# A change to a kernel

A Trainium2 kernel in Tile. Each change is traced through the code before it is run; then its result is given, and at the end why.

## The inputs

From the reference program:

~~~python
D_MODEL = 1024
BATCH = 1
SEQ = 2048
DEPTH = 1
CTX_LEN = 256
GRID_W = 64
MIX_WIDTH = 2 * D_MODEL
CONV_WIDTH = MIX_WIDTH // 2
SSM_WIDTH = MIX_WIDTH - CONV_WIDTH
CONV_TAPS = 31
CONV_PAD = CONV_TAPS // 2
SSM_GROUP = 16
SSM_GROUPS = SSM_WIDTH // SSM_GROUP
SSM_STATE = 64
DT_MIN = 1e-3
DT_MAX = 1e-1
EPS = 1e-6
IN_COLS = 3 * CONV_WIDTH + 2 * SSM_WIDTH
SPLITS = (CONV_WIDTH, 2 * CONV_WIDTH, 3 * CONV_WIDTH, 3 * CONV_WIDTH + SSM_WIDTH)
U_START = 3 * CONV_WIDTH
kernel_name = 'hybrid_conformer_s5_prefix_dit_layer'
_first_inputs = setup_inputs
_narrow_inputs = setup_inputs
~~~

The reference program's inputs, by name, type and shape:

~~~text
x: float32 [1, 2048, 1024]
c: float32 [1, 1024]
ctx: float32 [1, 256, 1024]
c_ctx: float32 [1024]
norm_g: float32 [1, 1024]
w_ada: float32 [1, 1024, 3072]
b_ada: float32 [1, 3072]
w_in: float32 [1, 1024, 5120]
conv_dw: float32 [1, 31, 1024]
conv_db: float32 [1, 1024]
conv_ln_g: float32 [1, 1024]
conv_ln_b: float32 [1, 1024]
ssm_a_re: float32 [1, 2, 64, 64]
ssm_a_im: float32 [1, 2, 64, 64]
ssm_log_dt: float32 [1, 2, 64]
ssm_b_re: float32 [1, 2, 64, 64, 16]
ssm_b_im: float32 [1, 2, 64, 64, 16]
ssm_c_re: float32 [1, 2, 64, 16, 64]
ssm_c_im: float32 [1, 2, 64, 16, 64]
ssm_d: float32 [1, 1024]
ssm_glu_w: float32 [1, 1024, 1024]
ssm_glu_b: float32 [1, 1024]
w_out: float32 [1, 2048, 1024]
final_g: float32 [1024]
~~~

## The kernel

This version passes the check below. Parts that the changes do not touch are left out, as marked.

~~~python
import math
from contextlib import ExitStack
import concourse.bass as bass
import concourse.tile as tile
from concourse import mybir
F32 = mybir.dt.float32
F32R = mybir.dt.float32r
I32 = mybir.dt.int32
AF = mybir.ActivationFunctionType
ALU = mybir.AluOpType
MUL, ADD, SUB = ALU.mult, ALU.add, ALU.subtract
P = 128
D = 1024
SEQ = 2048
CTX = 256
T = 8
NC_ = SEQ // T
NX = CTX // T
NCOL = NC_ + NX
KT = D // P
NB = SEQ // 512
GR = 64
GH = 16
TAPS = 31
PAD = TAPS // 2
GRIDW = 64
ROWS = SEQ // GRIDW
EPS = 1e-6
LN_QUARTER = ((), (0, 5, 8, 10), (0, 4, 7, 9), (0, 4, 7, 9))
H_LAST = (0, 2, 1, 3)
EARLY = 5
U_BEHIND = (1, 2, 4, 5, 6)
RATE = 4.8
GATES_AHEAD = 2
X_AT = (0, 3, 7, 9)
SQ_H = (0, 1)
MAGIC = 12582912.0
TWO_PI = 2.0 * math.pi
S_C, S_NG, S_BA, S_DW, S_DB, S_LG, S_LB, S_GB, S_D = 0, 16, 24, 48, 296, 304, 312, 320, 328
S_W = 344
C_ID, C_INV, C_POS, C_MASK, C_HPI, C_32, C_MAG = 0, 128, 256, 544, 560, 561, 562
C_W = 564
def _rsqrt(nc, pool, v, n, tag):
    it = pool.tile([P, n], I32, tag=f"{tag}i", name=f"{tag}i")
    y = pool.tile([P, n], I32, tag=f"{tag}y", name=f"{tag}y")
    p = pool.tile([P, n], F32, tag=f"{tag}p", name=f"{tag}p")
    nc.vector.tensor_scalar(it, v.bitcast(I32), 1, None, op0=ALU.logical_shift_right)
    nc.vector.tensor_scalar(y, it, -1.0, 1597463007.0, op0=MUL, op1=ADD)
    yf = y.bitcast(F32)
    for _ in range(3):
        nc.vector.scalar_tensor_tensor(p, yf, -0.5, yf, op0=MUL, op1=MUL)
        nc.vector.tensor_tensor(p, p, v, op=MUL)
        nc.vector.scalar_tensor_tensor(yf, p, 1.5, yf, op0=ADD, op1=MUL)
    return yf
class K:
    pass
def build(ctx: ExitStack, tc: tile.TileContext, ins: dict, out: bass.AP):
    nc = tc.nc
    DR = bass.MemoryType.DRAM
    PS = bass.MemoryType.PSUM
    const = ctx.enter_context(tc.tile_pool(name="const", bufs=1))
    dram = ctx.enter_context(tc.tile_pool(name="dram", bufs=1, space=DR))
    wp = ctx.enter_context(tc.tile_pool(name="wp", bufs=2))
    stage = ctx.enter_context(tc.tile_pool(name="stage", bufs=3))
    mm = ctx.enter_context(tc.tile_pool(name="mm", bufs=3, space=PS))
    parstack = ExitStack()
    par = parstack.enter_context(tc.tile_pool(name="par", bufs=1))
    u_d = [dram.tile([P, SEQ], F32, name=f"u_d{i}") for i in range(KT)]
    uc_d = [dram.tile([P, CTX], F32, name=f"uc_d{i}") for i in range(KT)]
    y_d = [dram.tile([P, SEQ], F32, name=f"y_d{i}") for i in range(KT)]
    sg_d = [dram.tile([P, SEQ], F32, name=f"sg_d{i}") for i in range(KT)]
    cg_d = [dram.tile([P, SEQ], F32, name=f"cg_d{i}") for i in range(KT)]
    cv_d = [dram.tile([P, SEQ], F32, name=f"cv_d{i}") for i in range(KT)]
    toe_d = [dram.tile([P, 240], F32, name=f"toe_d{i}") for i in range(GR // 4)]
    f_d = [dram.tile([P, 2, 4, P], F32, name=f"f_d{i}") for i in range(GR // 4)]
    gate_d = dram.tile([2, D], F32, name="gate_d")
    mix_d = [dram.tile([4, P, 16, P], F32, name=f"mix_d{i}") for i in range(NB)]
    cst = const.tile([P, C_W], F32, name="cst")
    nc.sync.dma_start(cst, ins["consts"])
    sml = const.tile([P, S_W], F32, name="sml")
# ... lines 81 to 86 left out
    lre = par.tile([P, GR, T], F32, name="lre")
    lim = par.tile([P, GR, T], F32, name="lim")
    mag8, frq, frh, frl, kbr, kbi = (par.tile([P, GR], F32, name=n)
                                     for n in ("mag8", "frq", "frh", "frl", "kbr", "kbi"))
    ada = const.tile([P, 16, 2], F32, name="ada")
    ga = const.tile([P, KT, 2], F32, name="ga")
# ... lines 93 to 97 left out
    def mm3(ps, wh, wl, rh, rl, first, end, link=False):
        i = nc.tensor.matmul(ps, wh, rh, start=first, stop=False)
        if (first or link) and last[0] is not None:
            tc.add_manual_dep(i.ins, last[0].ins.name, mybir.DependencyInfo(
                mybir.DependencyClass.NoSync, mybir.DependencyReason.DATA), reason="order")
        nc.tensor.matmul(ps, wh, rl, start=False, stop=False)
        last[0] = nc.tensor.matmul(ps, wl, rh, start=False, stop=end)
    hh, xraw = {}, {}
    vstack, tstack, xstack, hstack, pstack = (ExitStack() for _ in range(5))
    vp = vstack.enter_context(tc.tile_pool(name="vp", bufs=2))
    tp = tstack.enter_context(tc.tile_pool(name="toe", bufs=1))
    xbp = xstack.enter_context(tc.tile_pool(name="xb", bufs=2))
    hpool = {}
    for nb in (0, 1, 3):
        hpool[nb] = hstack.enter_context(tc.tile_pool(name=f"h{nb}", bufs=1, side="right"))
    tstack2 = ExitStack()
    gpp = tstack2.enter_context(tc.tile_pool(name="gpp", bufs=1, space=PS))
    nps = pstack.enter_context(tc.tile_pool(name="nps", bufs=2, space=PS))
    order = [None]
    def inorder(i):
        if order[0] is not None:
            tc.add_manual_dep(i.ins, order[0].ins.name, mybir.DependencyInfo(
                mybir.DependencyClass.NoSync, mybir.DependencyReason.DATA), reason="order")
        order[0] = i
    def load_x(nb):
        for k in range(KT):
            if nb == 2:
                xt = hpool[3].tile([P, 512], F32, tag=f"s{k}", name="xt")
            elif k < 7:
                xt = hpool[nb].tile([P, 512], F32, tag=f"s{8 + k}", name="xt")
            else:
                xt = xbp.tile([P, 512], F32, tag="x", bufs=6, name="xt")
            inorder(nc.sync.dma_start(xt, ins["x_t"][k * P:(k + 1) * P, nb * 512:(nb + 1) * 512]))
            xraw[k, nb] = xt
    def diag(rs, nt):
        dg = stage.tile([P, nt, P], F32, tag="sa", name="dg")
        st(dg, ident.unsqueeze(1).to_broadcast([P, nt, P]), float(D), rs.unsqueeze(2).to_broadcast([P, nt, P]),
           op0=MUL, op1=MUL)
        return dg
    def squares(xts, n, nb=None):
        if nb not in (2, 3):
            ss = nps.tile([P, n], F32, tag="ss", bufs=1, name="ss")
        for k in range(KT):
            if nb in SQ_H:
                sq = hpool[nb].tile([P, n], F32, tag=f"s{k}", name="sq")
            elif nb is not None and k == 0:
                sq = stage.tile([P, n], F32, tag="sa", name="sqa")
            else:
                sq = xbp.tile([P, n], F32, tag="sq", name="sq")
            act(sq, xts[k], AF.Square)
            if nb not in (2, 3):
                q = k % 4
                nc.tensor.matmul(ss[32 * q:32 * q + 32], inv[:, 0:32], sq, start=(k < 4), stop=(k >= 4),
                                 skip_group_check=True)
            elif k == 0:
                sc, one = sq, inv[:, 0:1]
            else:
                pt(sc, sc, sq, op=ADD)
        if nb not in (2, 3):
            sc, one = stage.tile([P, n], F32, tag="sa", name="ssc"), cst[:, C_32:C_32 + 1]
            act(sc, ss, AF.Copy)
        return sc, one
    def rms(tag, sums, n):
        nt = n // P
        sc, one = sums
        tm = nps.tile([P, nt], F32, tag="misc", bufs=1, name="sst")
        for i in range(nt):
            nc.tensor.matmul(tm[:, i:i + 1], sc[:, i * P:(i + 1) * P], one, start=True, stop=True)
        v = const.tile([P, nt], F32, tag="nv" + tag, name="nv")
        vs(v, tm, EPS, None, op0=ADD)
        rs = _rsqrt(nc, const, v, nt, "nr" + tag)
        rb = nps.tile([P, n], F32, tag="rb", name="rb")
        dg = diag(rs, nt)
        for i in range(nt):
            nc.tensor.matmul(rb[:, i * P:(i + 1) * P], inv, dg[:, i], start=True, stop=True)
        return rb
    def modulate(xts, rb, n, which, part_of):
        for k in range(KT):
            hi, lo = part_of(k)
            sh_ = ada[:, k, which:which + 1]
            st(xts[k], xts[k], ga[:, k, which:which + 1], rb, op0=MUL, op1=MUL)
            act(hi, xts[k], AF.Identity, bias=sh_)
            st(lo, xts[k], sh_, hi.bitcast(F32), op0=ADD, op1=SUB)
    def xs_of(nb):
        return [xraw[k, nb] for k in range(KT)]
    def part_of(nb):
        def f(k):
            hh[k, nb] = (hpool[nb].tile([P, 512], F32R, tag=f"s{2 * k}", name="hi"),
                         hpool[nb].tile([P, 512], F32R, tag=f"s{2 * k + 1}", name="lo"))
            return hh[k, nb]
        return f
    def weights(src, pool=wp, tag=""):
        raw = wp.tile([P, KT, P], F32, tag="wraw", bufs=1, name="wraw")
        nc.sync.dma_start(raw, src)
        return split(raw, pool, tag)
    def split(raw, pool=wp, tag=""):
        hi = pool.tile([P, KT, P], F32R, tag=f"whi{tag}", name="whi")
        lo = pool.tile([P, KT, P], F32R, tag=f"wlo{tag}", name="wlo")
        act(hi, raw, AF.Copy)
        pt(lo, raw, hi.bitcast(F32), op=SUB)
        return hi, lo
    def project(w, rhs, nb, ks=range(KT), ps=None):
        if ps is None:
            ps = mm.tile([P, 512], F32, tag="mm", name="ps")
        for k in ks:
            rh, rl = rhs[k, nb]
            mm3(ps, w[0][:, k], w[1][:, k], rh, rl, k == 0, k == KT - 1, k == ks[0])
        return ps
    def chain(m):
        tc.add_manual_dep(m.ins, last[0].ins.name, mybir.DependencyInfo(
            mybir.DependencyClass.NoSync, mybir.DependencyReason.DATA), reason="order")
    def w_in(ct):
        return weights(ins["w_in"][ct])
    late = K()
    def both(first, held, then):
        yield from first
        while held:
            yield glu(*held.pop())
        yield from then
    dlast = [None]
    def dv(i):
        if dlast[0] is not None:
            tc.add_manual_dep(i.ins, dlast[0].ins.name, mybir.DependencyInfo(
                mybir.DependencyClass.NoSync, mybir.DependencyReason.DATA), reason="order")
        dlast[0] = i
    def conv_tile(ct):
        v = vp.tile([P, SEQ], F32, tag="v", name="v")
        if ct < KT // 2:
            vq = v.rearrange("p (e c a) -> p a e c", e=2, a=T // 2)
            half = [v.rearrange("p (e r m) -> p e r m", e=2, m=GRIDW // 2)[:, e] for e in range(2)]
        else:
            vq = v.rearrange("p (c a e) -> p a e c", e=2, a=T // 2)
            half = [v.rearrange("p (m e w) -> p e m w", e=2, w=GRIDW)[:, e] for e in range(2)]
        return v, vq, half
    def glu_gate(vq, ps, nb):
        act(vq[:, nb], ps.rearrange("p (j c) -> p j c", j=2), AF.Sigmoid)
    def glu(vq, ps, nb):
        return vt(vq[:, nb], ps.rearrange("p (j c) -> p j c", j=2), vq[:, nb], op=MUL)
    def taps(ct, v, half):
        row = ct < KT // 2
        kw = sml[:, S_DW + TAPS * ct:S_DW + TAPS * (ct + 1)]
        M = GRIDW // 2 if row else ROWS // 2
        shp = [P, ROWS, M] if row else [P, M, GRIDW]
        q_shp = [P, ROWS, M + 1] if row else [P, M + 1, GRIDW]
        def at(t_, lo, hi):
            return t_[:, :, lo:hi] if row else t_[:, lo:hi, :]
        S_ = late.fir.tile(shp, F32, tag="S", name="fS")
        p_ = late.fps.tile(shp, F32, tag="P", name="fP")
        q_ = late.fir.tile(q_shp, F32, tag="Q", name="fQ")
        r_ = late.fps.tile(shp, F32, tag="R", name="fR")
        tap = (lambda j: kw[:, 2 * j + 15:2 * j + 16], lambda j: kw[:, 2 * j + 14:2 * j + 15],
               lambda j: comb[:, ct, j + 7:j + 8])
        act(p_, half[0], AF.Identity, scale=tap[0](0), bias=db[:, 0, ct:ct + 1])
        act(at(q_, 1, M + 1), half[1], AF.Copy, scale=tap[1](0))
        nc.gpsimd.memset(at(q_, 0, 1), 0.0)
        yield vt(S_, half[0], half[1], op=ADD)
        late.fr = act(r_, S_, AF.Identity, scale=tap[2](0), bias=db[:, 1, ct:ct + 1])
        todo = [(n, acc, src, o, j) for n, (acc, src, js, o) in enumerate((
            (p_, half[0], range(-7, 8), 0), (q_, half[1], range(-7, 9), 1), (r_, S_, range(-7, 9), 0)))
            for j in sorted(js, key=abs)[1:]]
        rank = {}
        for x in todo:
            rank.setdefault(x[0], []).append(x)
        for i in range(15):
            for n in range(3):
                if i < len(rank[n]):
                    n, acc, src, o, j = rank[n][i]
                    lo_, hi_ = max(-o, -j), min(M, M - j)
                    yield st(at(acc, lo_ + o, hi_ + o), at(src, lo_ + j, hi_ + j), tap[n](j),
                             at(acc, lo_ + o, hi_ + o), op0=MUL, op1=ADD)
        if row:
            y = [v.rearrange("p (a e r b) -> p e r b a", a=T // 2, e=2, r=ROWS)[:, e] for e in range(2)]
            tk = [t_.rearrange("p r (b a) -> p r b a", a=T // 2) for t_ in (p_, r_, S_)]
            qk = [q_[:, :, i:i + M].rearrange("p r (b a) -> p r b a", a=T // 2) for i in range(2)]
        else:
            y = [v.rearrange("p (j m e b) -> p e m b j", j=T, m=M, e=2)[:, e] for e in range(2)]
            tk = [t_.rearrange("p m (b j) -> p m b j", j=T) for t_ in (p_, r_, S_)]
            qk = [q_[:, i:i + M, :].rearrange("p m (b j) -> p m b j", j=T) for i in range(2)]
        yield vt(y[0], tk[0], qk[0], op=ADD)
        yield vt(S_, p_, at(q_, 1, M + 1), op=ADD)
        yield vt(y[1], tk[1], tk[2], op=SUB)
        nc.sync.dma_start(cv_d[ct], v)
    def b_load(q):
        bq = late.fir.tile([P, 2, 16, GH], F32, tag="bq", name="bq")
        for i, nm in enumerate(("b_re", "b_im")):
            nc.sync.dma_start(bq[:, i], ins[nm][:, 16 * q:16 * q + 16, :])
        return bq
    def bbar(q, bq):
        g_ = slice(16 * q, 16 * q + 16)
        shp = [P, 16, GH]
        bb = late.fir.tile([P, 33, GH], F32, tag="bb", name="bb")
        tb = stage.tile(shp, F32, tag="sa", name="tb")
        bbr, bbn = bb[:, 0:16], bb[:, 16:32]
        nc.gpsimd.memset(bb[:, 32], 0.0)
        a, b = (t_[:, g_].unsqueeze(2).to_broadcast(shp) for t_ in (br, bi))
        dv(vt(bbr, bq[:, 0], a, op=MUL))
        dv(vt(tb, bq[:, 1], b, op=MUL))
        dv(vt(bbr, bbr, tb, op=SUB))
        dv(vt(bbn, bq[:, 0], b, op=MUL))
        dv(vt(tb, bq[:, 1], a, op=MUL))
        dv(st(bbn, bbn, -1.0, tb, op0=MUL, op1=SUB))
        return bb
    def toeplitz():
        for b4 in range(GR // 4):
            g0 = 4 * b4
            cc = late.fir.tile([P, 2, 4, GH], F32, tag="cc", bufs=2, name="cc")
            for i, nm in enumerate(("c_re", "c_im")):
                nc.sync.dma_start(cc[:, i], ins[nm][:, g0:g0 + 4, :])
            if b4 % 4 == 0:
                bq = b_load(b4 // 4)
            fs, sums = [], []
            for h in range(2):
                ff = tp.tile([P, 2, 2, T, GH], F32, tag="ff", bufs=2, name="ff")
                shp = [P, 2, T, GH]
                g_ = slice(g0 + 2 * h, g0 + 2 * h + 2)
                cr, ci = (cc[:, i, 2 * h:2 * h + 2].unsqueeze(2).to_broadcast(shp) for i in range(2))
                lr_, li_ = (l[:, g_].unsqueeze(3).to_broadcast(shp) for l in (lre, lim))
                for i, (p, q, op) in enumerate(((lr_, li_, SUB), (li_, lr_, ADD))):
                    pp = late.fir.tile(shp, F32, tag="pp", bufs=4, name="pp")
                    pt(ff[:, i], cr, p, op=MUL)
                    pt(pp, ci, q, op=MUL)
                    sums.append((ff[:, i], pp, op))
                fs.append(ff)
            yield
            if b4 % 4 == 0:
                bb = bbar(b4 // 4, bq)
            yield
            for f_, pp, op in sums:
                dv(vt(f_, f_, pp, op=op))
            for h in range(2):
                nc.sync.dma_start(f_d[b4][:, :, 2 * h:2 * h + 2], fs[h].rearrange("p i g j h -> p i g (j h)"))
            yield
            tz = gpp.tile([P, 512], F32, tag="g", name="tz")[:, 0:2 * P].rearrange("p (d q) -> p d q", d=2)
            first = True
            for d in range(2):
                for i in range(2):
                    for pr, par in ((0, 0), (0, 1), (1, 0), (1, 1)):
                        sl = slice(64 * par, 64 * par + 64)
                        q4, n = 2 * pr + par, 16 * i + 4 * (b4 % 4) + 2 * pr + d
                        m = nc.tensor.matmul(tz[32 * q4:32 * q4 + 32, d],
                                             bb[sl, n:n + 2, :].rearrange("p g h -> p (g h)"),
                                             fs[pr][sl, i, d].rearrange("p j h -> p (j h)"),
                                             start=(i == 0), stop=(i == 1), skip_group_check=True)
                        if first:
                            chain(m)
                        first = False
            last[0] = m
            yield
            tzs = late.fir.tile([P, 240], F32, tag="tzs", name="tzs")
            act(tzs[:, 0:128], tz[:, 1], AF.Copy)
            act(tzs[:, 128:240], tz[:, 0, 16:128], AF.Copy)
            dv(vt(tzs[:, 112:128], tzs[:, 112:128], tz[:, 0, 0:16], op=ADD))
            dv(st(tzs[:, 112:128], mask, sml[:, S_D + b4:S_D + b4 + 1], tzs[:, 112:128], op0=MUL, op1=ADD))
            nc.sync.dma_start(toe_d[b4], tzs)
    def scan_in(ct, w, nbs):
        for nb in nbs:
            ps = project(w, hh, nb)
            us = stage.tile([P, 512], F32, tag="sa", name="us")
            act(us.rearrange("p (j c) -> p j c", j=2)[:, ::-1], ps.rearrange("p (j c) -> p j c", j=2), AF.Copy)
            nc.sync.dma_start(u_d[ct][:, (NB - 1 - nb) * 512:(NB - nb) * 512], us)
    def scan_in_ctx(ct, w):
        ps = mm.tile([P, CTX], F32, tag="mm", name="psc")
        for k in range(KT):
            mm3(ps, w[0][:, k], w[1][:, k], late.hch[:, k], late.hcl[:, k], k == 0, k == KT - 1)
        us = late.sp.tile([P, CTX], F32, tag="usc", bufs=4, name="usc")
        act(us.rearrange("p (j c) -> p j c", j=T)[:, ::-1], ps.rearrange("p (j c) -> p j c", j=T), AF.Copy)
        nc.sync.dma_start(uc_d[ct], us)
    gates = [(16 + ct, cg_d[ct]) for ct in range(KT)] + [(32 + ct, sg_d[ct]) for ct in range(KT)]
    def gate_tile(w, dst, nbs):
        for nb in nbs:
            ps = project(w, hh, nb)
            gs = stage.tile([P, 512], F32, tag="sa", name="gs")
            act(gs, ps, AF.Silu)
            nc.sync.dma_start(dst[:, nb * 512:(nb + 1) * 512], gs)
    def gate_tiles():
        for ct, dst in gates[:-2]:
            w = w_in(ct)
            for nb in range(NB):
                yield gate_tile(w, dst, (nb,))
        ws = [w_in(ct) for ct, _ in gates[-2:]]
        for nb in H_LAST:
            for w, (_, dst) in zip(ws, gates[-2:]):
                yield gate_tile(w, dst, (nb,))
    with tc.tile_pool(name="wa", bufs=4, side="right") as wap, \
            tc.tile_pool(name="st", bufs=1, side="right") as sp:
        are = sp.tile([P, GR], F32, name="are")
        aim = sp.tile([P, GR], F32, name="aim")
        ldt = sp.tile([P, GR], F32, name="ldt")
        inorder(nc.sync.dma_start(are, ins["a_re"]))
        inorder(nc.sync.dma_start(aim, ins["a_im"]))
        for d in range(2):
            inorder(nc.sync.dma_start(ldt[64 * d:64 * d + 64], ins["log_dt"][d:d + 1, :].broadcast_to([64, GR])))
        cxs = []
        for i in range(4):
            cr = xbp.tile([P, 2, CTX], F32, tag="x", bufs=6, name="cr")
# ... lines 393 to 395 left out
        for h in (1, 0):
            for k in range(KT):
                for c in range(2):
                    wa = hpool[3 if h else 1].tile([P, 512], F32, tag=f"s{2 * k + c}", name="wa")
# ... lines 400 to 403 left out
        for i, ct in enumerate([*range(24, 32), 8, 0, 24]):
            wa = wap.tile([P, KT, P], F32, tag="wa", name="wuc")
# ... lines 406 to 410 left out
        late.sp = sp
        sil = sp.tile([P, KT, 32], F32, name="sil")
# ... lines 413 to 415 left out
        def sm(dt=F32, tag=None):
            cnt[0] += 1
            return sp.tile([P, GR], dt, tag=tag or f"sm{cnt[0]}", name=f"sm{cnt[0]}")
# ... lines 419 to 440 left out
        vt(xr, are, dt_, op=MUL)
# ... lines 442 to 477 left out
        IH = 1.2734375
        IL = T / TWO_PI - IH
# ... lines 480 to 498 left out
        br = tp.tile([P, GR], F32, name="br")
        bi = tp.tile([P, GR], F32, name="bi")
        vt(den, are, are, op=MUL)
# ... lines 502 to 504 left out
        vt(br, lr1, are, op=MUL)
# ... lines 506 to 508 left out
        vt(bi, li, are, op=MUL)
# ... lines 510 to 527 left out
        for h in (1, 0):
            adps = (nps if h else mm).tile([P, 512], F32, tag="misc" if h else "mm", bufs=1 if h else 3, name="adps")
            for k in range(KT):
                for c in range(2):
                    nc.tensor.matmul(adps[32 * c:32 * c + 32], sil[:, k], was[h, k, c],
                                     start=(k == 0), stop=(k == KT - 1), skip_group_check=True)
            adc = stage.tile([64, 512], F32, tag="sa", name="adc")
            act(adc, adps[0:64], AF.Copy)
            adt = nps.tile([P, 4, 64], F32, tag="misc", bufs=1, name="adt")
# ... lines 537 to 546 left out
        late.hch = vp.tile([P, KT, CTX], F32R, tag="v", name="hch")
        late.hcl = vp.tile([P, KT, CTX], F32R, tag="v", name="hcl")
        modulate(cxs, rbc, CTX, 1, lambda k: (late.hch[:, k], late.hcl[:, k]))
        rbs = {0: rms("x", sums, 512)}
        def ctx_in(cts):
            for ct in cts:
                scan_in_ctx(ct, w0 if ct == 0 else split(uws[ct]))
        def modulated(nb):
            modulate(xs_of(nb), rbs[nb], 512, 0, part_of(nb))
            if nb + 1 < NB:
                rbs[nb + 1] = rms("x", squares(xs_of(nb + 1), 512, nb + 1), 512)
# ... lines 558 to 560 left out
        pw = [tp.tile([P, GR, T], F32, tag="ff", bufs=2, name="pw") for i in range(2)]
        tw = sp.tile([P, GR, 4], F32, name="tw")
# ... lines 563 to 584 left out
        db = vp.tile([P, 2, KT], F32, tag="db", bufs=1, name="db")
        comb = vp.tile([P, KT, 16], F32, tag="comb", bufs=1, name="comb")
# ... lines 587 to 594 left out
        wu = vp.tile([P, 2, KT, P], F32R, tag="v", name="wu")
        act(wu[:, 0], uws[10], AF.Copy)
        pt(wu[:, 1], uws[10], wu[:, 0].bitcast(F32), op=SUB)
    hpool[2] = hstack.enter_context(tc.tile_pool(name="h2", bufs=1, side="right", reuse_waits="tile"))
    silg = const.tile([P, KT], F32, name="silg")
    act(silg, sml[:, S_C:S_C + 16:2], AF.Silu)
    def gate_rows(k):
        for c in range(2):
            r = 64 * (k % 2) + 32 * c
            wg = stage.tile([P, 512], F32, tag="sa", name="wag")
            nc.sync.dma_start(wg, ins["w_ada"][k * P:(k + 1) * P, 2048 + c * 512:2560 + c * 512])
            nc.tensor.matmul(gps[r:r + 1], silg[:, k:k + 1], wg, start=(k < 2), stop=(k >= KT - 2),
                             skip_group_check=True)
    modulated(2)
    modulated(3)
    gps = gpp.tile([P, 512], F32, tag="g", name="gps")
# ... lines 611 to 617 left out
    def gate_out():
        for i in range(2):
            for c in range(2):
                gr = stage.tile([1, 512], F32, tag="sa", name="gr")
                g_ = act(gr, gps[64 * i + 32 * c:64 * i + 32 * c + 1], AF.Copy)
                tc.add_manual_dep(g_.ins, late.fr.ins.name, mybir.DependencyInfo(
                    mybir.DependencyClass.NoSync, mybir.DependencyReason.DATA), reason="order")
                nc.sync.dma_start(gate_d[i:i + 1, c * 512:(c + 1) * 512], gr)
    xstack.close()
    pstack.close()
    with tstack, tc.tile_pool(name="fir", bufs=1, reuse_waits="tile") as late.fir, \
            tc.tile_pool(name="firps", bufs=1, space=PS, reuse_waits="tile") as late.fps:
        late.fr, late.gated = None, False
        toe = toeplitz()
        fir, held, due = [taps(0, v, half)], [], [0.0]
        def drain():
            for i in fir[0]:
                dv(i)
        def beside():
# ... lines 637 to 640 left out
            for m in (n // 2, n - n // 2):
                for _ in range(m):
                    i = next(fir[0], None)
                    if i is None:
                        break
                    dv(i)
                while held:
                    dv(glu(*held.pop()))
            if late.fr is not None and not late.gated:
                late.gated = True
                gate_out()
        u = 1
        for i in range(1, KT):
# ... lines 654 to 668 left out
            for nb in range(NB):
                ps = project(w, hh, nb)
                beside()
                held.append((vq, ps, nb))
            before = fir[0]
            due[0] = 0.0
            fir[0] = both(before, held, taps(i, v, half))
        for _ in toe:
            pass
        tiles = gate_tiles()
# ... lines 679 to 689 left out
    with tc.tile_pool(name="ss", bufs=2, reuse_waits="tile") as s2p, tc.tile_pool(name="ss1", bufs=1, reuse_waits="tile") as s1p, \
            tc.tile_pool(name="ssps", bufs=1, space=PS, reuse_waits="tile") as sps:
        G = 2
        NBL = GR // G
        shp = [P, G, T, GH]
        KBs, blk = {}, {}
        def load(b):
            k = blk[b] = K()
            k.U = s2p.tile([P, G, NX + NC_ + NX], F32, tag="U", bufs=3, name="U")
# ... lines 699 to 705 left out
            if b % 2 == 0:
                B_ = [s1p.tile([P, 4, GH], F32, tag=f"B{i}", name=f"B{i}") for i in range(2)]
                for t_, nm in zip(B_, ("b_re", "b_im")):
                    nc.sync.dma_start(t_, ins[nm][:, G * b:G * b + 4, :])
                KBs[b // 2] = B_
        def load_out(b):
            k = blk[b]
            h2 = slice((b % 2) * G, (b % 2) * G + G)
            k.F = s2p.tile([P, 2, G, P], F32, tag="F", name="F")
            nc.sync.dma_start(k.F, f_d[b // 2][:, :, h2])
            k.M = s2p.tile([P, G, P], F32, tag="M", name="M")
            for g in range(G):
                gg = G * b + g
                tv = toe_d[gg // 4][32 * (gg % 4):32 * (gg % 4) + GH]
                nc.sync.dma_start(k.M[:, g], bass.AP(tv.tensor, tv.offset, [[GH, T], [240, GH], [1, P]]))
        def inputs(b):
# ... lines 722 to 724 left out
            if b % 2 == 0:
                B_ = KBs[b // 2]
                KB = KBs[b // 2] = [s2p.tile([P, 4, GH], F32, tag=f"KB{i}", name=f"KB{i}") for i in range(2)]
                kt = s1p.tile([P, 4, GH], F32, tag="kt", name="kt")
# ... lines 729 to 736 left out
            KB = KBs[b // 2]
            l = [t_[:, gs_].unsqueeze(3).to_broadcast(shp) for t_ in (lre, lim)]
            a = [t_[:, h2].unsqueeze(2).to_broadcast(shp) for t_ in KB]
            X = [s1p.tile(shp, F32, tag=f"X{i}", name=f"X{i}") for i in range(2)]
            xp = s1p.tile(shp, F32, tag="xp", name="xp")
# ... lines 742 to 747 left out
            et = mm.tile([P, G, 2, P], F32, tag="mm", name="et")
            for g in range(G):
                for i in range(2):
                    m = nc.tensor.transpose(et[:, g, i], X[i][:, g].rearrange("p j h -> p (j h)"), ident)
                    if g == 0 and i == 0:
                        chain(m)
            last[0] = m
            k = blk[b]
            k.E = s1p.tile([P, G, 2, P], F32, tag="E", name="E")
            late.e = act(k.E, et, AF.Copy)
        def frame(b):
            g0, k = G * b, blk[b]
            sn = k.sn = s2p.tile([P, G, NCOL], F32, tag="sn", name="sn")
            cs = k.cs = s2p.tile([P, G, NCOL], F32, tag="cs", name="cs")
# ... lines 762 to 770 left out
        def chunk_states(b):
            k = blk[b]
            S = sps.tile([P, 3, 512], F32, tag="S", name="S")
# ... lines 774 to 776 left out
            for d in range(2):
                for i in range(2):
                    o = (2 * d + i) * NCOL
                    c0 = 0
                    while c0 < NCOL:
                        c1 = min(NCOL, (o + c0) // 512 * 512 + 512 - o)
                        for g in range(G):
                            h_ = slice(64 * g, 64 * g + 64)
                            first = m is None
                            m = nc.tensor.matmul(Sf[h_, o + c0:o + c1], k.E[:, d, i, h_], seq[g][d][:, c0:c1],
                                                 start=True, stop=True, skip_group_check=True)
                            if first:
                                chain(m)
# ... lines 790 to 793 left out
        def turn_in(b):
            k = blk[b]
            tt = k.tt = [s1p.tile([P, G, NCOL], F32, tag=f"t{i}", name=f"t{i}") for i in range(4)]
            vt(tt[0], k.Sr, k.cs, op=MUL)
            vt(tt[1], k.Si, k.sn, op=MUL)
            vt(tt[2], k.Sr, k.sn, op=MUL)
            vt(tt[3], k.Si, k.cs, op=MUL)
            vt(tt[0], tt[0], tt[1], op=ADD)
            vt(tt[2], tt[2], tt[3], op=SUB)
        def recur(b):
            g0, k, tt = G * b, blk[b], blk[b].tt
            L = NCOL - 1
# ... lines 806 to 812 left out
            H = k.H = [s1p.tile([P, G, NC_], F32, tag=f"H{i}", name=f"H{i}") for i in range(2)]
# ... lines 814 to 819 left out
        def readout(b):
            k = blk.pop(b)
            Y = sps.tile([P, G, 512], F32, tag="Y", name="Y")[:, :, 0:NC_]
            for g in range(G):
                m = nc.tensor.matmul(Y[:, g], k.M[:, g], k.U[:, g, NX:NCOL], start=True, stop=False,
                                     skip_group_check=True)
                if g == 0:
                    chain(m)
            for i in range(2):
                for d in range(2):
                    for g in range(G):
                        h_ = slice(64 * g, 64 * g + 64)
                        hs = k.H[i][h_, d, ::-1] if d else k.H[i][h_, d]
                        m = nc.tensor.matmul(Y[:, g], k.F[h_, i, d], hs, start=False, stop=(i == 1 and d == 1),
                                             skip_group_check=True)
            last[0] = m
            ys = s1p.tile([P, G, NC_], F32, tag="ys", name="ys")
# ... lines 837 to 841 left out
        late.ys = {}
# ... lines 843 to 870 left out
    rpool = [ystack.enter_context(tc.tile_pool(name=n, bufs=1, side="right", reuse_waits="tile"))
             for n in ("y0", "gw0", "gw1", "y1")]
    mrp = ctx.enter_context(tc.tile_pool(name="mr", bufs=2, reuse_waits="tile"))
    lp = ctx.enter_context(tc.tile_pool(name="lx", bufs=1, reuse_waits="tile"))
    lps = ctx.enter_context(tc.tile_pool(name="lnps", bufs=1, space=PS, reuse_waits="tile"))
    ops = ctx.enter_context(tc.tile_pool(name="ops", bufs=3, space=PS, reuse_waits="tile"))
    gp = ystack.enter_context(tc.tile_pool(name="gl", bufs=2, reuse_waits="tile"))
    yy = {}
    def slot(i, shape, name):
        return [rpool[i // 4].tile(shape, F32R, tag=f"{n}{i}", name=name + n) for n in ("h", "l")]
    def mixed(nb, k):
        return mix_d[nb].rearrange("t p k q -> p t k q")[:, :, k, :]
    def part(hi, lo, raw, src, eng=vt):
        nc.sync.dma_start(raw, src)
        act(hi, raw, AF.Copy)
        eng(lo, raw, hi.bitcast(F32), op=SUB)
    fixed, tail = [False], {}
    def seq(e, i):
        if fixed[0]:
            if e in tail:
                behind(i, tail[e])
            tail[e] = i
        return i
    def behind(i, j):
        tc.add_manual_dep(i.ins, j.ins.name, mybir.DependencyInfo(
            mybir.DependencyClass.NoSync, mybir.DependencyReason.DATA), reason="order")
    def ld(dst, src_):
        return seq("SP", nc.sync.dma_start(dst, src_))
    def ac(*a_, **k_):
        return seq("ACT", act(*a_, **k_))
    def ve(*a_, **k_):
        return seq("DVE", vt(*a_, **k_))
    y2s = {}
    def y_load(nb, p):
        y2 = y2s[nb, p] = mrp.tile([P, 2, 512], F32, tag="mr", name="y2")
        for i in range(2):
            ld(y2[:, i], y_d[2 * p + i][:, nb * 512:(nb + 1) * 512])
    def places(nb, p):
        hi2, lo2 = slot((12 if nb % 2 else 0) + p, [P, 2, 512], "y")
        for i in range(2):
            yy[2 * p + i, nb] = (hi2[:, i], lo2[:, i])
        return hi2, lo2
    def gelu(y_, hi, lo):
        g_ = ac(y_, y_, AF.Gelu_apprx_tanh)
        ac(hi, y_, AF.Copy)
        ve(lo, y_, hi.bitcast(F32), op=SUB)
        return g_
    def activated(nb, p):
        gelu(y2s.pop((nb, p)), *places(nb, p))
    def layer_norm(nb):
        sl = slice(nb * 512, nb * 512 + 512)
        xs = []
        for ct in range(KT):
            if ct % 2 == 0:
                x2 = wp.tile([P, 2, 512], F32, tag="whi" if ct < 4 else "wlo", name="lx")
            ld(x2[:, ct % 2], cv_d[ct][:, sl])
            xs.append(x2[:, ct % 2])
        sm_ = lp.tile([P, 512], F32, tag="ls", name="lsum")
# ... lines 929 to 932 left out
        mu = lps.tile([P, 512], F32, tag="mu", name="mu")
        m = last[0] = chained(nc.tensor.matmul(mu, inv, sm_, start=True, stop=True))
        sq_ = lp.tile([P, 512], F32, tag="ls", name="lsq")
        for ct in range(KT):
# ... lines 937 to 939 left out
            else:
                s_ = stage.tile([P, 512], F32, tag="sa", name="ls")
# ... lines 942 to 944 left out
        va = lps.tile([P, 4], F32, tag="va", name="va")
        for i in range(4):
            m = nc.tensor.matmul(va[:, i:i + 1], sq_[:, i * P:(i + 1) * P], inv[:, 0:1], start=True, stop=True)
            if i == 0:
                chain(m)
        last[0] = m
        vv = const.tile([P, 4], F32, tag="nvx", name="vv")
# ... lines 952 to 954 left out
        def gate(p):
            gt = wp.tile([P, 2, 512], F32, tag="wraw", bufs=1, name="lg")
            for i in range(2):
                ld(gt[:, i], cg_d[2 * p + i][:, sl])
            return gt
        gt = gate(0)
        yield
        rb = lps.tile([P, 512], F32, tag="mu", name="rb")
        for i in range(4):
            m = nc.tensor.matmul(rb[:, i * P:(i + 1) * P], inv, dg[:, i], start=True, stop=True)
            if i == 0:
                chain(m)
# ... lines 967 to 982 left out
    def chained(m):
        chain(m)
        return m
    wo, wr = {}, {}
    def w_load(i):
        k = (i + 8) % 16
        wr[i] = wp.tile([P, 1024], F32, tag="whi" if i // 2 % 2 else "wlo", name="wor")
        ld(wr[i], ins["w_out"][k * P:(k + 1) * P, :])
    def w_split(i):
        raw = wr.pop(i)
        hi, lo = wo[(i + 8) % 16] = slot(i, [P, 1024], "wo")
        ac(hi, raw, AF.Copy)
        ve(lo, raw, hi.bitcast(F32), op=SUB)
    def mix_in(t_, hf):
        mr = mrp.tile([P, 8, P], F32, tag="mr", name="mr")
        ld(mr, mix_d[t_ // 4][t_ % 4][:, 8 * hf:8 * hf + 8])
        return mr
    def split_mix(mr, hf):
        mh = lp.tile([P, 8, P], F32R, tag=f"lx{2 * hf + 1}", name="mh")
        ml = lp.tile([P, 8, P], F32R, tag=f"lx{2 * hf}", name="ml")
        ac(mh, mr, AF.Copy)
        ve(ml, mr, mh.bitcast(F32), op=SUB)
        return mh, ml
    gw, lns = [], [layer_norm(nb) for nb in range(NB)]
    gts, yfs = {}, {}
    def gate_in(n):
        gts[n] = gp.tile([P, 512], F32, tag="gg", bufs=3, name="gg")
        ld(gts[n], sg_d[n % KT][:, n // KT * 512:(n // KT + 1) * 512])
    def gate_y(n):
        yf = yfs[n] = gp.tile([P, 512], F32, tag="yf", bufs=3, name="yf")
        hi, lo = yy[n % KT, n // KT]
        ve(yf, hi.bitcast(F32), lo.bitcast(F32), op=ADD)
        ve(yf, yf, gts.pop(n), op=MUL)
    def gated(n, ps):
        nb, ct = n // KT, n % KT
        sg = gp.tile([P, 512], F32, tag="gsg", name="gsg")
        ac(sg, ps, AF.Sigmoid, bias=sml[:, S_GB + ct:S_GB + ct + 1])
        yf = yfs.pop(n)
        ve(yf, yf, sg, op=MUL)
        ld(mixed(nb, KT + ct), yf.rearrange("p (t q) -> p t q", q=P))
    gbc = lp.tile([P, 1024], F32, name="gbc")
    mrs, ms = [None, None], {}
    def bias_in(src_):
        late.row = wp.tile([P, 1024], F32, tag="wraw", bufs=1, name="grow")
        ld(late.row, src_.broadcast_to([P, 1024]))
    def bias_add():
        ve(gbc, gbc, late.row, op=ADD)
    def ln():
        next(lns[0])
# ... lines 1032 to 1045 left out
    aside[24] += [bias_add, lambda: bias_in(ins["b_gate"])]
    aside[25] += [lambda: ms.__setitem__(1, split_mix(mrs[0], 1)), lambda: ms.__setitem__(0, split_mix(mrs[1], 0))]
    aside[26] += [bias_add]
    for n, todo in ((24, (0, 1)), (25, (2,)), (26, (3, 4)), (27, (5, 6)), (28, (7,)), (29, (8,)), (30, (9, 10)),
                    (31, (11, 12, 13, 14, 15))):
        for i in todo:
            aside[n].append(lambda i=i: w_split(i))
            if i + 4 < 16:
                aside[n].append(lambda i=i: w_load(i + 4))
    aside[27].append(lambda: mrs.__setitem__(0, mix_in(1, 1)))
    aside[28].append(lambda: mrs.__setitem__(1, mix_in(1, 0)))
    raws = [rpool[0].tile([P, 2, 512], F32, tag=f"l{p + 1}", name="yr") for p in range(3)]
    raws.append(wp.tile([P, 2, 512], F32, tag="wraw", bufs=1, name="yr"))
    for k in range(KT - 1):
        nc.sync.dma_start(raws[k // 2][:, k % 2], y_d[k][:, 0:512])
    for p in range(3):
        behind(gelu(raws[p], *places(0, p)), late.ys[NBL - 3] if p else late.e)
    hi2, lo2 = places(0, 3)
    behind(gelu(raws[3][:, 0], hi2[:, 0], lo2[:, 0]), late.ys[NBL - 3])
    for ct in range(KT):
        hi, lo = slot(4 + ct, [P, KT, P], "gw")
        raw = rpool[3].tile([P, KT, P], F32, tag=f"{'hl'[ct % 2]}{12 + ct // 2}", name="gwr")
        part(hi, lo, raw, ins["glu_w"][ct])
        gw.append((hi, lo))
    pss = [(mm if ct < 3 else ops).tile([P, 512], F32, tag="mm", name="ps") for ct in range(EARLY)]
    for ct in range(EARLY):
        project(gw[ct], yy, 0, range(KT - 1), pss[ct])
    nc.sync.dma_start(raws[3][:, 1], y_d[KT - 1][:, 0:512])
    fixed[0] = True
    for n in range(3):
        gate_in(n)
    y_load(1, 0)
    y_load(1, 1)
    gate_y(0)
    gate_in(3)
    gate_y(1)
    gelu(raws[3][:, 1], hi2[:, 1], lo2[:, 1])
    for p in range(2):
        activated(1, p)
        y_load(1, p + 2)
    for n in range(NB * KT):
        ct, nb = n % KT, n // KT
        if n < EARLY:
            ps = project(gw[ct], yy, nb, [KT - 1], pss[ct])
        else:
            ps = project(gw[ct], yy, nb, ps=(mm if n % 2 else ops).tile([P, 512], F32, tag="mm", name="ps"))
        if n + 4 < NB * KT:
            gate_in(n + 4)
        gated(n, ps)
        if n + 2 < NB * KT:
            gate_y(n + 2)
        for f in aside[n]:
            f()
    fixed[0] = False
    ystack.close()
    with tc.tile_pool(name="op", bufs=2, reuse_waits="tile") as op:
        ov = out.rearrange("(c j) d -> j c d", j=T)
        xv = ins["x"].rearrange("(c j) d -> j c d", j=T)
        def row(t_):
            return t_ // 2, slice((t_ % 2) * P, (t_ % 2 + 1) * P)
        def evacuate(i, cs_, ps, xt, sq):
            n = cs_.stop - cs_.start
            tm = stage.tile([P, 512], F32, tag="sa", name="tm")[:, 0:n]
            vt(tm, ps, gbc[:, cs_], op=MUL)
            vt(xt[:, cs_], tm, xt[:, cs_], op=ADD)
            act(tm, xt[:, cs_], AF.Square, accum_out=sq[:, i:i + 1])
        def finish(t_, cols, xt, sq):
            for i in range(2, len(cols)):
                vt(sq[:, 0:1], sq[:, 0:1], sq[:, i - 1:i], op=ADD)
            vt(sq[:, 0:1], sq[:, 0:1], sq[:, len(cols) - 1:len(cols)], op=ADD)
            vs(sq[:, 0:1], sq[:, 0:1], 1.0 / D, EPS, op0=MUL, op1=ADD)
            rs = _rsqrt(nc, op, sq[:, 0:1], 1, "ors")
            if t_ < 15:
                st(xt, xt, rs, fg, op0=MUL, op1=MUL)
                nc.sync.dma_start(ov[row(t_)[0], row(t_)[1], :], xt)
                return
            act(xt[:, 0:512], late.gx[:, 0:512], AF.Identity, scale=rs)
            vs(xt[:, 512:1024], late.gx[:, 512:1024], rs, None, op0=MUL)
            nc.scalar.dma_start(ov[row(t_)[0], row(t_)[1], 0:512], xt[:, 0:512])
            nc.sync.dma_start(ov[row(t_)[0], row(t_)[1], 512:1024], xt[:, 512:1024])
        fg = op.tile([P, 1024], F32, bufs=1, name="fg")
        nc.sync.dma_start(fg, ins["final_g"].broadcast_to([P, 1024]))
        for t_ in range(16):
            pool = mm if t_ % 2 == 0 else ops
            cols = [slice(0, 512), slice(512, 1024)] if t_ < 15 else [slice(0, 512), slice(512, 768), slice(768, 1024)]
            pss = [pool.tile([P, 512], F32, tag="mm", name="pso")[:, 0:c.stop - c.start] for c in cols]
            xt = op.tile([P, 1024], F32, tag="ox", name="ox")
            nc.sync.dma_start(xt, xv[row(t_)[0], row(t_)[1], :])
            sq = op.tile([P, 3], F32, tag="osq", name="osq")
            parts = {}
            def product(k8, i):
                mh, ml = parts[k8]
                for k in range(8):
                    w = wo[8 * k8 + k]
                    mm3(pss[i], mh[:, k], ml[:, k], w[0][:, cols[i]], w[1][:, cols[i]],
                        k8 == 1 and k == 0, k8 == 0 and k == 7, k == 0)
            for k8 in (1, 0):
                if t_ == 0:
                    parts[k8] = ms[k8]
                else:
                    parts[k8] = split_mix(mrs[1 - k8], k8)
                if 0 < t_ < 15:
                    mrs[1 - k8] = mix_in(t_ + 1, k8)
                if t_ < 15:
                    for i in range(2):
                        product(k8, i)
                        if k8 == 0:
                            evacuate(i, cols[i], pss[i], xt, sq)
                        if t_ < 12 and 4 * (t_ % 4) + 2 * (1 - k8) + i in LN_QUARTER[t_ // 4 + 1]:
                            next(lns[t_ // 4 + 1])
            if t_ == 15:
                for i in range(3):
                    product(1, i)
                    product(0, i)
                    evacuate(i, cols[i], pss[i], xt, sq)
                    if i == 0:
                        late.gx = wp.tile([P, 1024], F32, tag="wraw", bufs=1, name="gx")
                    vt(late.gx[:, cols[i]], xt[:, cols[i]], fg[:, cols[i]], op=MUL)
            finish(t_, cols, xt, sq)
_INS = ['x', 'x_t', 'ctx_t', 'w_ada', 'w_in', 'glu_w', 'w_out', 'final_g', 'b_gate', 'a_re', 'a_im', 'log_dt',
        'b_re', 'b_im', 'c_re', 'c_im', 'smalls', 'consts']
def _layout(i):
    import numpy as np
    def chan(v, n):
        return np.asarray(v).reshape(n, P).T
    a = {}
    a['x'] = np.asarray(i['x'])[0]
    a['x_t'] = np.asarray(i['x'])[0].reshape(NC_, T, D).transpose(2, 1, 0).reshape(D, SEQ)
    a['ctx_t'] = np.asarray(i['ctx'])[0].reshape(NX, T, D).transpose(2, 1, 0).reshape(D, CTX)
    a['w_ada'] = np.asarray(i['w_ada'])[0]
    a['w_in'] = np.asarray(i['w_in'])[0].reshape(KT, P, 40, P).transpose(2, 1, 0, 3)
    a['glu_w'] = np.asarray(i['ssm_glu_w'])[0].reshape(KT, P, KT, P).transpose(2, 1, 0, 3)
    a['w_out'] = np.asarray(i['w_out'])[0]
    a['final_g'] = np.asarray(i['final_g']).reshape(1, D)
    a['b_gate'] = np.asarray(i['b_ada'])[:, 2 * D:]
    for n in ('re', 'im'):
        a['a_' + n] = np.asarray(i['ssm_a_' + n])[0].reshape(2, GR // 2, 2, 64).transpose(2, 3, 1, 0).reshape(P, GR)
        a['b_' + n] = (np.asarray(i['ssm_b_' + n])[0].reshape(2, GR // 2, 2, 64, GH).transpose(2, 3, 1, 0, 4)
                       .reshape(P, GR, GH))
        a['c_' + n] = (np.asarray(i['ssm_c_' + n])[0].reshape(2, GR // 2, 2, GH, 64).transpose(2, 4, 1, 0, 3)
                       .reshape(P, GR, GH))
    a['log_dt'] = np.asarray(i['ssm_log_dt'])[0].reshape(2, GR // 2, 2).transpose(2, 1, 0).reshape(2, GR)
    sml = np.zeros((P, S_W), np.float32)
    sml[:, S_C:S_C + 16:2] = chan(i['c'], 8)
    sml[:, S_C + 1:S_C + 16:2] = chan(i['c_ctx'], 8)
    sml[:, S_NG:S_NG + 8] = chan(i['norm_g'], 8)
    sml[:, S_BA:S_BA + 24] = chan(i['b_ada'], 24)
    sml[:, S_DW:S_DW + 248] = np.asarray(i['conv_dw'])[0].reshape(TAPS, KT, P).transpose(2, 1, 0).reshape(P, 248)
    sml[:, S_DB:S_DB + 8] = chan(i['conv_db'], 8)
    sml[:, S_LG:S_LG + 8] = chan(i['conv_ln_g'], 8)
    sml[:, S_LB:S_LB + 8] = chan(i['conv_ln_b'], 8)
    sml[:, S_GB:S_GB + 8] = chan(i['ssm_glu_b'], 8)
    sd = np.asarray(i['ssm_d']).reshape(16, 4, GH)
    for q in range(4):
        sml[32 * q:32 * q + GH, S_D:S_D + 16] = sd[:, q].T
    a['smalls'] = sml
    cst = np.zeros((P, C_W), np.float32)
    cst[:, C_ID:C_ID + P] = np.eye(P)
    cst[:, C_INV:C_INV + P] = 1.0 / D
    cst[:, C_POS:C_POS + NCOL] = np.arange(NCOL) - NX
    for q in range(4):
        cst[32 * q:32 * q + GH, C_MASK:C_MASK + GH] = np.eye(GH)
    cst[:, C_HPI] = math.pi / 2
    cst[:, C_32] = 1.0 / 32
    cst[:, C_MAG], cst[:, C_MAG + 1] = MAGIC, -MAGIC
    a['consts'] = cst
    return {k: np.ascontiguousarray(v) for k, v in a.items()}
def kernel(**inputs):
    import numpy as np
    import concourse.bacc as bacc
    from concourse.bass_utils import run_bass_kernel_spmd
    nc = bacc.Bacc("TRN2", target_bir_lowering=False, num_devices=1)
    lay = _layout(inputs)
    arrays, ins = {}, {}
    for name in _INS:
        arr = lay[name]
        arrays[f"in_{name}"] = arr
        ins[name] = nc.dram_tensor(f"in_{name}", arr.shape, mybir.dt.from_np(arr.dtype), kind="ExternalInput").ap()
    out = nc.dram_tensor("out_0", (SEQ, D), F32, kind="ExternalOutput").ap()
    with tile.TileContext(nc, schedule_with_timeline_sim=True) as tc, ExitStack() as ctx:
        build(ctx, tc, ins, out)
    r = run_bass_kernel_spmd(nc, [arrays], core_ids=[0])
    return r.results[0]["out_0"].reshape(1, SEQ, D)
~~~

## The check

Each version is built for the chip and then run in the instruction-level simulator with its race detector on. The run must end, and the outputs must be finite and agree with the reference within bounds. A version can fail by a data race, a semaphore race, a deadlock, NaN or inf, wrong values, a read of memory that it has not written, or a refusal by the build. The simulator fills memory that was never written with NaN and refuses most reads of bytes that still belong to an earlier tile. Tile gives a tile its slot at its first write; tiles of one tag take their slots in the order in which the code first writes them, while other ready work may be reordered; a deadlock over slots is found when the kernel is built. The race detector takes semaphore waits and drains, with what follows from them, as order. Queue order serves between TensorE's matmuls and transposes, except in the row-tile case below; on another engine it does not order a compute instruction's write after an earlier compute instruction's read, whatever the distance. It also counts as data races, when nothing orders them, two engines on one PSUM bank and 32-partition quadrant, reads included; two matmuls from different row tiles of one tiling mode into one bank and quadrant; and two Pool instructions in which different Q7 cores both read or both write the same 16 partitions, the cores being counted from each operand's start partition. A wait on an engine's compute instruction covers its earlier compute instructions. Most reads of SBUF or PSUM bytes last written under another tensor's name are refused, padding included.

## Change 1, to the kernel above

~~~diff
--- before.py
+++ after.py
@@ -286,7 +286,7 @@
         g_ = slice(16 * q, 16 * q + 16)
         shp = [P, 16, GH]
         bb = late.fir.tile([P, 33, GH], F32, tag="bb", name="bb")
-        tb = stage.tile(shp, F32, tag="sa", name="tb")
+        tb = late.fir.tile(shp, F32, tag="pp", bufs=4, name="tb")
         bbr, bbn = bb[:, 0:16], bb[:, 16:32]
         nc.gpsimd.memset(bb[:, 32], 0.0)
         a, b = (t_[:, g_].unsqueeze(2).to_broadcast(shp) for t_ in (br, bi))
@@ -1146,9 +1146,16 @@
                     parts[k8] = split_mix(mrs[1 - k8], k8)
                 if 0 < t_ < 15:
                     mrs[1 - k8] = mix_in(t_ + 1, k8)
+                if t_ == 0 and k8 == 0:
+                    for k in range(8):
+                        for i in range(2):
+                            w = wo[k]
+                            mm3(pss[i], ms[0][0][:, k], ms[0][1][:, k], w[0][:, cols[i]], w[1][:, cols[i]],
+                                False, k == 7, True)
                 if t_ < 15:
                     for i in range(2):
-                        product(k8, i)
+                        if t_ > 0 or k8 == 1:
+                            product(k8, i)
                         if k8 == 0:
                             evacuate(i, cols[i], pss[i], xt, sq)
                         if t_ < 12 and 4 * (t_ % 4) + 2 * (1 - k8) + i in LN_QUARTER[t_ // 4 + 1]:
~~~

### Trace

1. The hunks, in order.
 - Hunk 1, `bbar`: `tb`, shape [P,16,GH], moves from `stage` tag "sa" (3 slots) to `late.fir` tag "pp" (`bufs=4`), the tag that `toeplitz` uses for `pp`.
 - Hunk 2, output loop, `t_ == 0 and k8 == 0`: an added loop of 8 x 2 `mm3` calls on `pss[0]` and `pss[1]`, alternating the two tiles for each k.
 - Hunk 2, second part: `product(k8, i)` is skipped at `t_ == 0`, `k8 == 0`.

2. Hunk 1, size. A `pp` tile is [P,2,T,GH] = 2*8*16 = 256 fp32, or 1024 bytes per partition. `tb` is 16*16 = 256 fp32, also 1024 bytes. The slot size of the tag does not change, so the pool does not grow.

3. Hunk 1, who holds the slots. In `toeplitz` at b4 = 0, the loop `for h in range(2)` with its inner loop over two (p, q, op) runs four times. Each trip does `pp = late.fir.tile(shp, F32, tag="pp", bufs=4, name="pp")` and then writes it with `pt(pp, ci, q, op=MUL)`. That makes pp0, pp1, pp2 and pp3, all four slots of the tag. Each is put in `sums`, to be read only later by `dv(vt(f_, f_, pp, op=op))`. The generator then yields.

4. Hunk 1, the fifth tile. After that yield, `if b4 % 4 == 0: bb = bbar(b4 // 4, bq)` runs at b4 = 0. Its `tb` is the fifth tile of tag "pp", and its first write is `dv(vt(tb, bq[:, 1], b, op=MUL))`. Tiles of one tag are first written in code order, so `tb` cannot take a slot before pp0 to pp3. It has to take one that a `pp` frees, and the earliest is that of pp0.

5. When is pp0 free? Its only reader is the first `dv(vt(f_, f_, pp, op=op))`, which the code issues after `bbar` and one more yield. Could the scheduler move that read ahead of `tb`'s write? By data alone it could, since `ff` and `pp` do not depend on `bb` or `tb`. But `dv` stops it: `tc.add_manual_dep(i.ins, dlast[0].ins.name, ...)` ties every `dv` instruction behind the one before it. Within `bbar` the chain is bbr product, `tb` product, bbr subtract, bbn product, second `tb` product, bbn. Any FIR taps or `glu` that `beside` inserts come next in the same chain, and then the four sums. So the read of pp0 is behind the write of `tb`.

6. The cycle at b4 = 0: the write of `tb` needs the slot of pp0; that slot needs the read by the first sum; that sum is ordered behind the write of `tb` through `dlast`. No other slot helps, since pp1 to pp3 are also read by sums later in the chain. An earlier b4 cannot have left a slot, as this is the first. In the version before, `tb` took a "sa" slot of `stage`, whose tenants do not wait on these sums.

7. Trips b4 = 1, 2 and 3 call no `bbar`, so four tiles are rotated with each sum freeing its own. At b4 = 4, 8 and 12 the same cycle would recur.

8. Hunk 2, values. For `t_ == 0` at k8 = 1, `product(1, i)` opens both groups with `k8 == 1 and k == 0` as start. The added loop passes first=False and end=`k == 7`. It reads `ms[0]`, which is `parts[0]`, and `wo[k]`, which equals `wo[8 * 0 + k]`. Each output still gets all 8 k terms of half 0, in the same k order.

9. Hunk 2, does alternating between two open groups lose sums? `pss[0]` and `pss[1]` are separate PSUM tiles, so separate banks. The Trainium skill's PSUM page has a start flag clear only the bank of its own output, and the added calls set no start. Link=True chains each `mm3` triple behind the last one in code order, which is a forward chain and closes no cycle.

10. Hunk 2, evacuation. `evacuate(0, ...)` now follows the last matmul of both tiles in code; it reads `pss[0]` after its k = 7 stop, by the tracked dependency. The `wo` operands for k 0 to 7 come from `w_split(8..15)`, queued at aside[29] to aside[31], all before this loop. This part looks sound.

11. Weighing: hunk 2 closes. Hunk 1 makes a fifth live tile in a four-slot tag, whose slot can only be freed by an instruction explicitly ordered behind its first write. That holds on every schedule and is met when the build allocates slots, before any run. The forecast is a deadlock found by the build.

Verdict before the run: it deadlocks (chance of passing: 3 in 100).

### Result

The version deadlocked.

~~~text
DeadlockException: Deadlock detected!
Tile bb_2538 (needed by I-2540, InstMemset from kernel.py::291) is waiting for a slot of tag 'bb' (without tag= or offset=, a tile's tag is its name) of pool 'fir' (bufs=1); all of that tag's slots are held by bb_1809.
Tile bq_2491 (needed by I-2492, InstDMACopy from kernel.py::283) is waiting for a slot of tag 'bq' (without tag= or offset=, a tile's tag is its name) of pool 'fir' (bufs=1); all of that tag's slots are held by bq_1742.
Tile ff_1948 (needed by I-1950, InstTensorTensor from kernel.py::317) is waiting for a slot of tag 'ff' (without tag= or offset=, a tile's tag is its name) of pool 'toe' (bufs=2); all of that tag's slots are held by ff_1745, ff_1752.
Tile cc_2314 (needed by I-2315, InstDMACopy from kernel.py::305) is waiting for a slot of tag 'cc' (without tag= or offset=, a tile's tag is its name) of pool 'fir' (bufs=2); all of that tag's slots are held by cc_1945, cc_2122.
Tile fQ_2215 (needed by I-2219, InstMemset from kernel.py::252) is waiting for a slot of tag 'Q' of pool 'fir' (bufs=1); all of that tag's slots are held by fQ_1761.
Tile tb_1810 (needed by I-1813, InstTensorTensor from kernel.py::294) is waiting for a slot of tag 'pp' of pool 'fir' (bufs=4); all of that tag's slots are held by pp_1746, pp_1749, pp_1753, pp_1756.
Tile wraw_2451 (needed by I-2452, InstDMACopy from kernel.py::191) is waiting for a slot of tag 'wraw' (without tag= or offset=, a tile's tag is its name) of pool 'wp' (bufs=1); all of that tag's slots are held by wraw_2276.
Tile whi_2278 (needed by I-2280, InstActivation from kernel.py::196) is waiting for a slot of tag 'whi' (without tag= or offset=, a tile's tag is its name) of pool 'wp' (bufs=2); all of that tag's slots are held by whi_1910, whi_2084.
If the tiles on a line above must be live at the same time, raise bufs= for their tag or give some of them another tag.
  line 1232, in kernel: with tile.TileContext(nc, schedule_with_timeline_sim=True) as tc, ExitStack() as ctx:
~~~

## Trying a fix

Step 6 found it: tb_1810 waits for a 'pp' slot while pp_1746, pp_1749, pp_1753 and pp_1756 hold all four until sums behind it. The repair tried here writes `tb` before those tiles; moving the `bbar` call does so without growing the pool.

~~~diff
--- before.py
+++ after.py
@@ -306,4 +306,5 @@
             if b4 % 4 == 0:
                 bq = b_load(b4 // 4)
+                bb = bbar(b4 // 4, bq)
             fs, sums = [], []
             for h in range(2):
@@ -320,6 +321,4 @@
                 fs.append(ff)
             yield
-            if b4 % 4 == 0:
-                bb = bbar(b4 // 4, bq)
             yield
             for f_, pp, op in sums:
~~~

`tb` now comes before the trip's four `pp` tiles. The fourth waits for the last read of `tb`, which stands earlier in the code and in the `dv` chain, so no cycle remains. At b4 = 4, 8 and 12 the older `pp` tiles and `bb` have all their uses behind them. No slot grows and both yields stay. The vector chain may wait for the `bq` load, which depends only on earlier work. The output loop could still hide a fault, though its sums look intact. Chance of passing: 90 in 100.

The patched version passed the check.

The run confirms that writing `tb` before the trip's four `pp` tiles removes the cycle in the build and passes the check; it was not run on a chip. The patch cures the fault and keeps `tb` in the "pp" tag. It adds an order: at the trips that call `bbar`, the fourth `pp` product waits for the last read of `tb`, and the yield between the `bq` load and `bbar` is gone. No run tested the output loop alone.

## Why change 1 failed

The deciding rule is Tile's stated one: a tile takes its slot at its first write, in code order within a tag. The order edge behind the slot wait is in the code, where `dv` ties its instructions through `dlast`. Before the change `tb` took a "sa" slot of `stage`, so its write needed nothing from the later sums. The message's other waits are likely consequences of this one.

On a chip. The build stops while the instructions are being ordered, so no program exists and nothing reaches a chip.

The trace in hindsight. The forecast was right. Step 5 decided it: it tested whether the scheduler could move a sum ahead of `tb`'s write, and the `dlast` edge in `dv` closed that way out. Steps 3, 4 and 6 hold as well. The argument of steps 8 to 10, on the reordered `mm3` loop at `t_ == 0`, rests largely on printed lines; the patched version keeps that loop, and its pass is consistent with them without testing the loop alone. The recurrence at b4 = 4, 8 and 12 in step 7 was not seen, since the build stopped at the first.

To carry over. When a temporary is moved to a tag whose slots are all filled before it, check whether the reads that free those slots are ordered, by data or by manual dependencies, behind the temporary's own first write.
